# A change to a kernel

A Trainium2 kernel in raw Bass. Each change is traced through the code before it is run; then its result is given, and at the end why.

## The inputs

From the reference program:

~~~python
D_MODEL = 1024
BATCH = 1
SEQ = 256
DEPTH = 2
N_MIXERS = 2
N_HEADS = 8
HEAD_DIM = D_MODEL // N_HEADS
DIFF_HALF = HEAD_DIM // 2
MOBA_BLOCK = 256
MOBA_TOPK = 3
Q_BLOCK = 128
D_FF = -(-8 * D_MODEL // (3 * 256)) * 256
N_BUCKETS = 32
MAX_EXACT = N_BUCKETS // 2
MAX_DISTANCE = 2048
N_MOBA_LAYERS = (DEPTH + 1) // 2
N_DIFF_LAYERS = DEPTH // 2
RMS_EPS = 1e-6
NEG_INF = -1e30
DEPTH_2 = 1
N_MIXERS_2 = 3
CONF_CONV_WIDTH = 31
POOL_WINDOWS = (2, 4, 8, 16)
POOL_GROUPS = len(POOL_WINDOWS)
POOL_GROUP_DIM = D_MODEL // POOL_GROUPS
SHORT_CONV_WIDTH = 3
FFN_CONV_WIDTH = 3
D_FF_2 = 2816
LN_EPS = 1e-5
N_A = (DEPTH_2 + N_MIXERS_2 - 1) // N_MIXERS_2
N_B = (DEPTH_2 + N_MIXERS_2 - 2) // N_MIXERS_2
N_C = (DEPTH_2 + N_MIXERS_2 - 3) // N_MIXERS_2
_drawn_inputs = setup_inputs
def setup_inputs(seed=0):
    out = dict(first_inputs(seed))
    for name, value in second_inputs(seed + 1).items():
        if name != "x":
            out[name + "_2"] = value
    return out
def setup_inputs(seed=0):
    import zlib
    import numpy as np
    out = dict(_drawn_inputs(seed))
    spreads = {}
    factors = {'mod_b_2': 2.814,
     'norm_pre_mix_2': 5.671,
     'norm_post_mix_2': 6.04,
     'norm_pre_ffn_2': 4.676,
     'norm_post_ffn_2': 6.213,
     'a_pw1_b_2': 8.0,
     'a_dw_b_2': 7.641,
     'a_ln_g_2': 5.156,
     'a_ln_b_2': 8.0,
     'a_pw2_b_2': 8.0,
     'f_dw_b_2': 8.0}
    for name, (base, spread) in spreads.items():
        noise = np.random.default_rng([zlib.crc32(name.encode()), seed]).standard_normal(out[name].shape)
        drawn = base * np.exp(spread * noise) if base else spread * noise
        out[name] = __import__('jax').numpy.asarray(drawn.astype(out[name].dtype))
    for name, factor in factors.items():
        out[name] = (out[name] * factor).astype(out[name].dtype)
    return out
~~~

## The kernel

This version passes the check below. Parts that the changes do not touch are left out, as marked.

~~~python
from contextlib import ExitStack
import concourse.bass as bass
from concourse import mybir
F32 = mybir.dt.float32
F32R = mybir.dt.float32r
ALU = mybir.AluOpType
ACT = mybir.ActivationFunctionType
AX = mybir.AxisListType
P = 128
S = 256
D = 1024
H = 8
KT = D // P
TT = S // P
FT = 22
FF = FT * P
CONV = 31
NP = 13
EPS, LN_EPS = 1e-6, 1e-5
LAMBDA_INIT = 0.8 - 0.6 * 0.7408182206817179
REL = 384
BLK = 512
NBLK = 6 * D // BLK
FIRST = 2 * D // BLK
PADW = S + CONV - 1
LAST = 5
HEAD_QUARTERS = (0, 0, 1, 5, 9, 13, 17, 21, 24)
NORM, PW1B, DWB, LNG, LNB, SUB = 0, 48, 64, 72, 80, 88
FDW, ADW = 89, 89 + 8 * FT
COLS = ADW + CONV * KT
PAR_ROWS = (16, 89, 4 * FT, 4 * FT, 16 * KT, 15 * KT)
USE = {0: (0, 0, 0, 0), 1: (4, 4, 4, 4), 2: (15, 15, 15, 4), 3: (19, 19, 19, 8),
       4: (30, 30, 30, 8), 5: (34, 34, 32, 10)}
ROWS = {0: 0, 1: 8, 2: 30, 3: 38, 5: 60}
STEPS = {1: 0, 3: 22, 4: 44, 5: 52}
HEADS = {0: 0, 2: 8}
GATE_BANK = {0: 1, 1: 0, 2: 2, 3: 0, 4: 0, 5: 0}
NI_A, NI_F, NI_C = H // 2, FT // 2, KT // 2
def build(nc, x, c, rel_bias, ada_w, ada_b, norm_g, moba_w_qkv, moba_w_o, diff_w_qkv, diff_w_o,
# ... lines 40 to 43 left out
    with ExitStack() as ctx:
        def sb(name, shape, dt=F32):
            return ctx.enter_context(nc.sbuf_tensor(name, shape, dt))
        def sem(name):
            return ctx.enter_context(nc.semaphore(name))
        rel_small = nc.dram_tensor("rel_small", (H, REL), F32, kind="Internal").ap()
        raw = sb("raw", [P, 8, D])
# ... lines 51 to 54 left out
        xt_eps = sb("xt", [P, TT, D + 1])
        xs_pad = sb("xs", [P, TT, D + 1])
# ... lines 57 to 74 left out
        Y = ctx.enter_context(nc.psum_tensor("Y", [P, 4, 512], F32))
        work = ctx.enter_context(nc.psum_tensor("work", [P, 4, 512], F32))
        xt, xs = xt_eps[:, :, 0:D], xs_pad[:, :, 0:D]
# ... lines 78 to 108 left out
                at = sum(PAR_ROWS[g0:g])
                par_bank.append(Y[:, bank, at:at + PAR_ROWS[g]])
        def x_parts(s, k0, k1):
            if s == 0:
                return work[:, k0 // 2, :].rearrange("p (k n) -> p k n", k=2)
            banks, at = ((work, 0), (Y, 0), (Y, 2), (work, 2))[k0 // 2]
            at += k0 % 2
            return banks[:, at:at + k1 - k0, 0:S]
        def x_bank(s, k):
            if s == 0:
                return work[:, k // 2, (k % 2) * S:(k % 2 + 1) * S]
            return x_parts(s, k - k % 2, k - k % 2 + 2)[:, k % 2, :]
        def h_parts_before(s):
            return 4 + 5 * (s - 1) if s else 0
        mod_bank = {s: Y[:, 3, :] if s == 0 else work[:, 3, :] for s in range(6)}
        ssx, rsx = small[:, 0:2], small[:, 4:6]
        msy, rsy = small[:, 8:10], small[:, 10:12]
        ssy = sb("ssy", [P, 2 * TT])
        mhalf, eps2 = small[:, 12:13], small[:, 13:14]
        mmax, mneg = small[:, 14:18], small[:, 18:22]
        msum, mrec = small[:, 22:26], small[:, 26:30]
        lrec = small[:, 30:32]
        sso, mso, rso = small[:, 32:34], small[:, 34:36], small[:, 36:38]
        subg = small[:, 38:39]
        lamv, lame, lamf = small[:, 40:42], small[:, 42:44], small[:, 44:46]
        lneps, ln_ms, ln_rs = small[:, 48:49], small[:, 50:52], small[:, 52:54]
        ld = [sem(f"unit_loaded{u}") for u in range(8)]
        hi = [sem(f"unit_hi{u}") for u in range(8)]
        lo = [sem(f"unit_lo{u}") for u in range(8)]
        used = [sem(f"unit_multiplied{u}") for u in range(8)]
        ada_ld = [sem(f"ada_loaded{k}") for k in range(4)]
        odd_ld = [sem(f"first_odd_loaded{k}") for k in range(4)]
        gemv, first_mm, scale_done = sem("gemv_steps"), sem("first_quarters_multiplied"), sem("first_scale_done")
        acc_zero, acc_bias = sem("acc_zero"), [sem(f"acc_bias{n}") for n in range(1, 7)]
        c_loaded, par_loaded, x_loaded = sem("c_loaded"), sem("par_loaded"), sem("x_loaded")
        rel_loaded, rel_mm, rel_row = sem("rel_loaded"), sem("rel_mm"), sem("rel_row")
        rel_stored, bias_loaded = sem("rel_stored"), sem("bias_loaded")
        lam_loaded, lam_seq, lam_exp = sem("lam_loaded"), sem("lam_seq"), sem("lam_exp")
        b2_loaded, gain_loaded = sem("b2_loaded"), sem("gain_loaded")
        id_zero, consts = sem("id_zero"), sem("consts")
        par_T, cols_ready, csil_ready = sem("par_T"), sem("cols_ready"), sem("csil_ready")
        ssx_done, rsx_done = sem("ssx_done"), sem("rsx_done")
        ssy_done, msy_done, rsy_done = sem("ssy_done"), sem("msy_done"), sem("rsy_done")
        xs_ready = sem("xs_ready")
        hT, h32v, h32a, hhi, hlo = sem("hT"), sem("h32v"), sem("h32a"), sem("h_hi_done"), sem("h_lo_done")
        x_ready, y_done, y_tmp = sem("x_ready"), sem("y_done"), sem("y_tmp")
        mod_cols, mod_cols_used = sem("mod_cols"), sem("mod_cols_used")
        mod_ga, mod_gf = sem("mod_ga"), sem("mod_gf")
        mod_ga_used, mod_gf_used = sem("mod_ga_used"), sem("mod_gf_used")
        gate_done, act_done = sem("gate_done"), sem("act_done")
        ahi, alo = sem("a_hi_done"), sem("a_lo_done")
        taps_ready = sem("taps_ready")
        cv_g0, cv_g, cv_u, cv_seq = sem("cv_g0"), sem("cv_g"), sem("cv_u"), sem("cv_seq")
        q_ev, k_ev, s_mm, sb_done, mx_done = sem("q_ev"), sem("k_ev"), sem("s_mm"), sem("sb_done"), sem("mx_done")
        ng_done, ex_done, rc_done = sem("ng_done"), sem("ex_done"), sem("rc_done")
        p_done, pT_mm, pT_ev = sem("p_done"), sem("pT_mm"), sem("pT_ev")
# ... lines 165 to 175 left out
        stored = sem("stored")
        block = ctx.enter_context(nc.Block())
        def need(eng, s, v):
            if not (isinstance(v, int) and v <= 0):
                eng.wait_ge(s, v)
        def sweep(eng, peel, n, s, body):
            for i in range(peel):
                body(i, True)
            end = n - 1 if s % 2 else n
            if end - peel > 1:
                with eng.Fori(peel, end) as i:
                    body(i, True)
            elif end > peel:
                body(peel, True)
            if s % 2:
                body(n - 1, s < LAST)
        def first_raw(b, k):
            return ada_raw[:, k, :, :] if b % 2 == 0 else raw[:, 4 + k, :].rearrange("p (k n) -> p k n", k=2)
        def first_ld(b, k):
            return ada_ld[k] if b % 2 == 0 else odd_ld[k]
# ... lines 196 to 202 left out
        def _(sp):
            def load(u, n, src):
                need(sp, hi[u], n)
                need(sp, lo[u], n)
                dst = raw[:, u, :]
                if len(src.shape) == 3:
                    dst = dst.rearrange("p (k n) -> p k n", k=KT)
                sp.dma_start(dst, src).then_inc(ld[u], 16)
            def col_unit(w, at):
                return w[:, bass.ds(at, P)].rearrange("(k p) n -> p k n", p=P)
            def row_unit(w, at):
                return w[bass.ds(at, P), :]
            def unit(s, p, i, j):
                at = i * (2 * P) + j * P
                if s in (0, 2):
                    src = col_unit(qkv_w[s][0], at + p * D) if p < 3 else row_unit(o_w[s][0], at)
                elif s == 4:
                    src = col_unit(a_pw1_w_2[0], at + p * D)
                else:
                    src = col_unit(in_w[s], at + p * FF) if p < 2 else row_unit(out_w[s], at)
                load(2 * p + j, i + USE[s][p], src)
            def pw2_pair(r, p, n):
                for j in range(2):
                    load(2 * p + j, n, row_unit(a_pw2_w_2[0], (2 * r + j) * P))
            def ada_quarters(layer, b, ks):
                m8 = (b + NBLK * layer) * 8
                for k in ks:
                    need(sp, gemv, m8 + (2 * k - 6))
                    sp.dma_start(ada_raw[:, k, :, :],
                                 ada[layer][k * 2 * P:(k + 1) * 2 * P, bass.ds(b * BLK, BLK)]
                                 .rearrange("(k p) n -> p k n", p=P)).then_inc(ada_ld[k], 16)
            def first_block(b):
                for k in range(4):
                    if b > 1:
                        sp.wait_ge(gemv, 8 * (b - 2) + 2 * k + 2)
                    sp.dma_start(first_raw(b, k),
                                 ada[0][k * 2 * P:(k + 1) * 2 * P, b * BLK:(b + 1) * BLK]
                                 .rearrange("(k p) n -> p k n", p=P)).then_inc(first_ld(b, k), 16)
            def ada_block(layer, b):
                ada_quarters(layer, b, range(4))
            def units(s, slots, i, j):
                for p in slots:
                    unit(s, p, i, j)
# ... lines 246 to 307 left out
                        ffn_loads(i, 0)
                        ffn_loads(i, 1)
                    ffn_loads(NI_F, 0)
                    ffn_loads(NI_F, 1)
                    if more:
                        if s == 1:
                            units(2, (2,), 0, 0)
                            units(2, (2,), 0, 1)
                        else:
                            pw2_pair(0, 2, USE[4][2])
                            pw2_pair(1, 3, USE[4][3])
                        ada_block(s // 2 + 1, NBLK - 3)
            for t in range(TT):
                sp.wait_ge(x_ready, 2 * LAST + t + 1)
                sp.dma_start(out[0, t * P:(t + 1) * P, :], xt[:, t, :]).then_inc(stored, 16)
            sp.wait_ge(stored, 16 * TT)
        @block.gpsimd
        def _(pool):
            def row(src):
                return bass.AP(src.tensor, src.offset, [[0, P], [1, D]])
            def acc_init(n, layer, lo_c, hi_c):
                for at in range(lo_c, hi_c, D):
                    pool.memset(acc[:, at:at + D], 0.0).then_inc(acc_zero, 1)
                pool.wait_ge(acc_zero, 6 * ((n - 1) // 2) + hi_c // D)
                bias = ada_b[layer:layer + 1, lo_c:hi_c] if layer < 2 else mod_b_2[0:1, lo_c:hi_c]
                pool.dma_start(acc[0:1, lo_c:hi_c], bias).then_inc(acc_bias[n - 1], 16)
            def gains(layer):
                need(pool, x_ready, 4 * layer)
                post = ((norm_g[layer, 1], norm_g[layer, 3]) if layer < 2
                        else (norm_post_mix_2[0], norm_post_ffn_2[0]))
                for g, src in zip((Ga, Gf), post):
                    pool.dma_start(g[:], row(src)).then_inc(gain_loaded, 16)
                if layer == 2:
                    pool.dma_start(b2row, a_pw2_b_2[0:1, :]).then_inc(b2_loaded, 16)
            def rstd_y(s, t):
                c = slice(t, t + 1)
                pool.wait_ge(msy_done, 2 * s + t + 1)
                pool.tensor_tensor(rsy[:, c], msy[:, c], mhalf, ALU.pow).then_inc(rsy_done, 1)
            acc_init(1, 0, 0, 2 * D)
            pool.memset(ident[:], 0.0).then_inc(id_zero, 1)
# ... lines 348 to 352 left out
            pool.memset(eps2, 2 * EPS).then_inc(consts, 1)
            pool.memset(xt_eps[:, :, D:D + 1], (D * EPS) ** 0.5).then_inc(consts, 1)
            pool.memset(lneps, LN_EPS).then_inc(consts, 1)
            acc_init(2, 0, 2 * D, 6 * D)
            pool.wait_ge(consts, 6)
            for s in range(LAST + 1):
                for t in range(TT):
                    pool.wait_ge(ssx_done, 2 * s + t + 1)
                    pool.tensor_tensor(rsx[:, t:t + 1], ssx[:, t:t + 1], mhalf, ALU.pow).then_inc(rsx_done, 1)
                if s in (2, 4):
                    pool.wait_ge(mod_gf, s // 2)
# ... lines 364 to 380 left out
                if s == 2:
                    def head_rstd(i):
                        for at in range(2 * TT):
                            t = at % TT
                            pool.wait_ge(oss, i * 4 + at + 1)
                            pool.tensor_tensor(mso[:, t:t + 1], sso[:, t:t + 1], eps2, ALU.add).then_inc(oms, 1)
                            pool.wait_ge(oms, i * 4 + at + 1)
                            pool.tensor_tensor(rso[:, t:t + 1], mso[:, t:t + 1], mhalf, ALU.pow)\
                                .then_inc(ors, 1)
# ... lines 390 to 397 left out
        def _(pe):
            def col_product(dst, u, n, early=None, before=None):
                pe.wait_ge(lo[u], n + 1)
                for k in range(KT):
                    if early is not None and (k % 2 == 0 or early and k == 1):
                        pe.wait_ge(hlo, h_parts_before(early) + (k // 2 + 1 if early == 0 else (1, 2, 3, 0, 4, 0, 5)[k]))
                    ws = slice(k * P, (k + 1) * P)
                    for m, (w, h) in enumerate(((whi, h_hi), (whi, h_lo), (wlo, h_hi))):
                        mm = pe.matmul(dst, w[:, u, ws], h[:, k, :], start=(k == 0 and m == 0),
                                       stop=(k == KT - 1 and m == 2))
                        if before is not None and k == 0 and m == 0:
                            mm.then_inc(before, 1)
                mm.then_inc(used[u], 1)
            def row_tile(a_h, a_l, u, n, t, first=False, end=False):
# ... lines 412 to 420 left out
                else:
# ... lines 422 to 425 left out
                    if t == TT - 1:
                        mm.then_inc(used[u], 1)
            def row_product(a_h, a_l, u, n, first=False, end=False, half_way=None):
                row_tile(a_h, a_l, u, n, 0, first, end)
                if half_way:
                    half_way()
                row_tile(a_h, a_l, u, n, 1, first, end)
            def mod_columns(s, layer, b0):
                for b in range(b0, b0 + 2 * D // BLK):
                    pe.wait_ge(gemv, 8 * (NBLK * layer + b + 1))
                    for n in range(BLK // P):
                        m, at = (b - b0) * (BLK // P) + n, b * BLK + n * P
                        mm = pe.matmul(mod_bank[s][:, m:m + 1], acc[:, at:at + P], ones[:, 0:1], start=True, stop=True)
                mm.then_inc(mod_cols, 1)
            def mod_first(layer):
                pe.wait_ge(mod_gf_used, layer)
                mod_columns(2 * layer, layer, 0)
            def mod_gate_half(base, bank, f):
                return pe.matmul(work[:, bank + f, :], ones[:], acc[:, base + f * BLK:base + (f + 1) * BLK],
                                 start=True, stop=True)
            def mod_gate(base, bank, done):
                mod_gate_half(base, bank, 0)
                mod_gate_half(base, bank, 1).then_inc(done, 1)
            def mod_gate_a(layer):
                pe.wait_ge(gemv, 8 * (NBLK * layer + 6))
                mod_gate(2 * D, GATE_BANK[2 * layer], mod_ga)
            def mod_next(layer):
                pe.wait_ge(mod_ga_used, layer + 1)
                mod_columns(2 * layer + 1, layer, 3 * D // BLK)
            def mod_gate_f(layer):
                pe.wait_ge(gemv, 8 * NBLK * (layer + 1))
                mod_gate(5 * D, GATE_BANK[2 * layer + 1], mod_gf)
            def pre_norm(s):
                if s % 2:
                    pe.wait_ge(mod_ga_used, s // 2 + 1)
                need(pe, x_ready, 2 * s)
                for t in range(TT):
                    pe.wait_ge(xs_ready, 2 * s + t + 1)
                    for k in range(KT):
                        if s and t == 0 and k == KT - 1:
                            pe.wait_ge(mod_cols_used, s + 1)
                        mm = pe.transpose(x_bank(s, k)[:, t * P:(t + 1) * P], xs[:, t, k * P:(k + 1) * P], ident[:])
                        if t == TT - 1:
                            mm.then_inc(hT, 1)
            def first_columns(b):
                pe.wait_ge(first_ld(b, 0), 16 * (b // 2 + 1))
                for n in range(BLK // P):
                    m = b * (BLK // P) + n
                    for q in range(2):
                        mm = pe.matmul(mod_bank[0][:, KT + m:KT + m + 1], first_raw(b, 0)[:, q, n * P:(n + 1) * P],
                                       csil[:, q:q + 1], start=(q == 0), stop=(q == 1))
                mm.then_inc(first_mm, 1)
            def first_sums(b):
                pe.wait_ge(gemv, 8 * (b + 1))
                for n in range(BLK // P):
                    m, at = b * (BLK // P) + n, b * BLK + n * P
                    mm = pe.matmul(mod_bank[0][:, m:m + 1], acc[:, at:at + P], ones[:, 0:1], start=True, stop=True)
                if b == FIRST - 1:
                    mm.then_inc(mod_cols, 1)
            def par_columns(g):
                rows = PAR_ROWS[g]
                pe.transpose(par_bank[g], prow[0:rows, g, :], ident[0:rows, 0:rows]).then_inc(par_T, 1)
# ... lines 488 to 503 left out
            def attention(s):
                hb, rb, nb, nb3 = HEADS[s], ROWS[s], USE[s][0], USE[s][3]
                def head_out_T(T, n):
                    pe.wait_ge(osn, (T - hb) * 2 + 2)
                    pe.wait_ge(v_ev, n)
                    for t in range(TT):
                        mm = pe.transpose(work[:, 1, S + t * P:S + (t + 1) * P], osc[:, t * P:(t + 1) * P], ident[:])
                    mm.then_inc(oT_mm, 1)
                def probs_T(T, more=True):
                    pe.wait_ge(p_done, T * 2 + 2)
                    pe.wait_ge(q_ev, (T + 2 if more else T + 1))
                    for m in range(3):
                        mm = pe.transpose(work[:, 0, m * P:(m + 1) * P], pr[:, 0, m * P:(m + 1) * P], ident[:])
                    mm.then_inc(pT_mm, 1)
# ... lines 518 to 561 left out
                def w_o(i, j, first=False, end=False, half_way=None):
                    pe.wait_ge(alo, i * 2 + (rb + j + 1))
                    row_product(a_hi[:, j, :], a_lo[:, j, :], 6 + j, i + nb3, first, end, half_way)
                lag = 2 if s == 0 else 3
                def step(i, j):
                    n = i * 2 + j
                    T = n + hb
# ... lines 569 to 589 left out
                T = hb + H
# ... lines 591 to 613 left out
                def down(i, j, first=False):
                    pe.wait_ge(alo, i * 2 + (rb + j + 1))
                    row_product(a_hi[:, j, :], a_lo[:, j, :], 4 + j, i + nb2, first)
                def last_down(j, t):
                    pe.wait_ge(alo, rb + FT - 1 + j)
                    row_tile(a_hi[:, j, :], a_lo[:, j, :], 4 + j, NI_F - 1 + nb2, t, end=bool(j))
# ... lines 620 to 653 left out
            def conformer():
                nb, fb = USE[4][0], STEPS[4]
                def conv(i, j):
                    T = i * 2 + j
                    pe.wait_ge(ulo, T + 1)
                    need(pe, conv_done, T - 1)
                    for m in range(NP):
                        pe.wait_ge(diag_done, T * NP + (m + 1))
                        for n, (w, u) in enumerate(((0, u_hi), (0, u_lo), (1, u_hi))):
                            mm = pe.matmul(Y[:, j, 0:S], diag[w][:, m, :], u[:, j, m:m + S],
                                           start=(m == 0 and n == 0), stop=(m == NP - 1 and n == 2))
                        mm.then_inc(diag_used, 1)
                def mean_sum(t, first=False, end=False):
                    pe.wait_ge(conv_done, t + 1)
                    mm = pe.matmul(Y[:, 2, 0:S], ones[:], convT[:, bass.ds(t, 1), :].rearrange("p a n -> p (a n)"),
                                   start=first, stop=end)
                    if end:
                        mm.then_inc(mean_mm, 1)
# ... lines 672 to 686 left out
                def both(i, more):
                    step(i, 0)
                    step(i, 1)
# ... lines 690 to 725 left out
            for s in range(LAST + 1):
                if s:
                    pre_norm(s)
                    pe.wait_ge(x_ready, 2 * s)
                else:
                    pe.wait_ge(rel_row, 1)
# ... lines 732 to 738 left out
        @block.scalar
        def _(act):
            def prep(u, n):
                act.wait_ge(ld[u], n * 16 + 16)
                need(act, used[u], n)
                act.activation(whi[:, u, :], raw[:, u, :], ACT.Copy).then_inc(hi[u], 1)
            def pre_stats(s):
                if s == 0:
                    act.wait_ge(consts, 6)
                for t in range(TT):
                    if s == 0:
                        act.wait_ge(x_loaded, 32)
                    else:
                        act.wait_ge(x_ready, 2 * (s - 1) + t + 1)
                    act.activation(xs_pad[:, t, :], xt_eps[:, t, :], ACT.Square, scale=D ** -0.5,
                                   accum_out=ssx[:, t:t + 1]).then_inc(ssx_done, 1)
            def params(dst, src, s):
                act.dma_start(dst, src).then_inc(s, 16)
            def rows(src):
                return src.rearrange("a (r p) -> (a r) p", p=P)
            params(prow[0:8, 0, :], rows(c), c_loaded)
            params(prow[8:16, 0, :], rows(c_2), c_loaded)
            for t in range(TT):
                params(xt[:, t, :], x[0, t * P:(t + 1) * P, :], x_loaded)
            params(relt[:], rel_bias, rel_loaded)
            params(onehot, bucket_onehot, rel_loaded)
# ... lines 765 to 781 left out
            for t in range(TT):
                act.wait_ge(rsx_done, t + 1)
                act.activation(xs[:, t, :], xt[:, t, :], ACT.Copy, scale=rsx[:, t:t + 1]).then_inc(xs_ready, 1)
            at = 0
            for bank, g0, g1 in ((1, 1, 4), (2, 4, 6)):
# ... lines 787 to 792 left out
            def pre_norm(s):
                if s:
                    pre_stats(s)
                act.wait_ge(mod_cols_used, s + 1)
                def scaled(k):
                    act.wait_ge(hT, KT * s + k + 1)
                    bank = x_bank(s, k)
                    act.activation(bank, bank, ACT.Identity, scale=colA[:, k:k + 1],
                                   bias=colB[:, k:k + 1]).then_inc(h32a, 1)
                def high(k0, k1, by_v, by_a):
                    need(act, h32v, h_parts_before(s) + by_v)
                    need(act, h32a, (4 + 3 * (s - 1) if s else 0) + by_a)
                    act.activation(h_hi[:, k0:k1, :], x_parts(s, k0, k1), ACT.Copy).then_inc(hhi, 1)
                if s == 0:
                    scaled(2)
                    scaled(3)
                    high(0, 2, 2, 0)
                    high(2, 4, 2, 2)
                    scaled(6)
                    scaled(7)
                    high(4, 6, 4, 2)
                    high(6, 8, 4, 4)
                else:
                    high(0, 1, 1, 0)
                    scaled(2)
                    high(1, 2, 2, 0)
                    high(2, 4, 3, 1)
                    scaled(5)
                    high(4, 6, 4, 2)
                    scaled(6)
                    high(6, 8, 5, 3)
            def post_norm(s, u, n):
                for t in range(TT):
                    for f in range(2):
                        b = 2 * t + f
                        if b < 3:
                            act.wait_ge(y_done, 3 * s + b + 1)
                        else:
                            act.wait_ge(used[u], n + 1)
                        act.activation(xs[:, t, f * 512:(f + 1) * 512], Y[:, b, :], ACT.Square, scale=D ** -0.5,
                                       accum_out=ssy[:, b:b + 1]).then_inc(ssy_done, 1)
            def attention(s):
                hb, rb, nb, nb3 = HEADS[s], ROWS[s], USE[s][0], USE[s][3]
                ne = 2 if s == 0 else 4
                def probs_T(T):
                    act.wait_ge(pT_mm, T + 1)
                    need(act, pv_mm, T)
                    act.activation(pT, work[:, 0, 0:3 * P], ACT.Copy).then_inc(pT_ev, 1)
                def out_hi(i, j):
                    if s == 0:
                        act.wait_ge(pv_mm, i * 2 + (hb + j + 1))
                        src, by = work[:, 3, 0:S], 1.0
                    else:
                        act.wait_ge(oT_mm, i * 2 + (j + 1))
                        src, by = work[:, 1, S:2 * S], subg
                    need(act, used[6 + j], i + nb3)
                    act.activation(a_hi[:, j, :], src, ACT.Copy, scale=by).then_inc(ahi, 1)
                def squares(T):
                    act.wait_ge(ocp, T - hb + 1)
                    for t in range(TT):
                        need(act, oT_mm, T - hb)
                        act.activation(osc[:, t * P:(t + 1) * P], oraw[:, t * P:(t + 1) * P], ACT.Square,
                                       scale=0.125, accum_out=sso[:, t:t + 1]).then_inc(oss, 1)
                def step(i, j):
                    n = i * 2 + j
                    T = n + hb
# ... lines 859 to 898 left out
                T = hb + H
# ... lines 900 to 906 left out
            def gated(s):
                rb, fb, nb, nb2 = ROWS[s], STEPS[s], USE[s][0], USE[s][2]
                gate = gate_of[s]
                def step(i, j, more):
                    start = isinstance(i, int) and i == 0
                    F = i * 2 + (fb + j)
# ... lines 913 to 937 left out
                def both(i, more):
                    step(i, 0, more)
                    step(i, 1, more)
                sweep(act, 1, NI_F, s, both)
            def conformer():
# ... lines 943 to 949 left out
                def step(i, j, more):
                    start = isinstance(i, int) and i == 0
                    T = i * 2 + j
                    F = T + fb
# ... lines 954 to 973 left out
                def both(i, more):
                    step(i, 0, more)
                    step(i, 1, more)
# ... lines 977 to 1025 left out
        def _(dve):
            def prep(u, n):
                dve.wait_ge(hi[u], n + 1)
                dve.tensor_tensor(wlo[:, u, :], raw[:, u, :], whi[:, u, :].bitcast(F32),
                                  ALU.subtract).then_inc(lo[u], 1)
            def gemv_step(layer, b, q):
                k, m = q // 2, b + NBLK * layer
                if q % 2 == 0:
                    dve.wait_ge(ada_ld[k], (m - FIRST // 2) * 16 + 16)
                if q:
                    dve.wait_ge(gemv, m * 8 + q)
                at = acc[:, bass.ds(b * BLK, BLK)]
                ccol = (8 if layer == 2 else 0) + q
                dve.scalar_tensor_tensor(at, ada_raw[:, k, q % 2, :], csil[:, ccol:ccol + 1], at,
                                         ALU.mult, ALU.add).then_inc(gemv, 1)
            def first_step(b, q):
                q0 = 0 if b < FIRST // 2 else 2
                if q % 2 == 0:
                    dve.wait_ge(first_ld(b, q // 2), 16 * (b // 2 + 1))
                if q > q0:
                    dve.wait_ge(gemv, b * 8 + q)
                at = acc[:, b * BLK:(b + 1) * BLK]
                dve.scalar_tensor_tensor(at, first_raw(b, q // 2)[:, q % 2, :], csil[:, q:q + 1], at,
                                         ALU.mult, ALU.add).then_inc(gemv, 1 + q0 if q == q0 else 1)
            def gemv_start(n):
                dve.wait_ge(acc_bias[n - 1], 16)
            def columns(s):
                dve.wait_ge(mod_cols, s + 1)
                dve.wait_ge(cols_ready, 2)
                scale = mod_bank[s][:, KT:2 * KT]
                if s == 0:
                    dve.tensor_copy(first_scale[:], mod_bank[0][:, 2 * KT:3 * KT]).then_inc(scale_done, 1)
                    dve.wait_ge(scale_done, 1)
                    dve.tensor_tensor(first_scale[:], first_scale[:], scale, ALU.add).then_inc(scale_done, 1)
                    dve.wait_ge(scale_done, 2)
                    scale = first_scale[:]
                dve.scalar_tensor_tensor(colA[:], scale, 1.0,
                                         cols[:, NORM + KT * s:NORM + KT * (s + 1)], ALU.add, ALU.mult)
                dve.tensor_copy(colB[:], mod_bank[s][:, 0:KT]).then_inc(mod_cols_used, 1)
            def pre_norm(s):
                if s:
                    for t in range(TT):
                        dve.wait_ge(rsx_done, 2 * s + t + 1)
                        dve.tensor_scalar(xs[:, t, :], xt[:, t, :], rsx[:, t:t + 1], None,
                                          ALU.mult).then_inc(xs_ready, 1)
                        if t == 0:
                            columns(s)
                else:
                    columns(s)
                dve.wait_ge(mod_cols_used, s + 1)
                def scaled(k):
                    dve.wait_ge(hT, KT * s + k + 1)
                    bank = x_bank(s, k)
                    dve.tensor_scalar(bank, bank, colA[:, k:k + 1], colB[:, k:k + 1], ALU.mult,
                                      ALU.add).then_inc(h32v, 1)
                def low(k0, k1, n):
                    dve.wait_ge(hhi, h_parts_before(s) + n)
                    dve.tensor_tensor(h_lo[:, k0:k1, :], x_parts(s, k0, k1), h_hi[:, k0:k1, :].bitcast(F32),
                                      ALU.subtract).then_inc(hlo, 1)
                if s == 0:
                    for k in (0, 1, 4, 5):
                        scaled(k)
                    for p in range(4):
                        low(2 * p, 2 * p + 2, p + 1)
                else:
                    scaled(0)
                    scaled(1)
                    low(0, 1, 1)
                    scaled(3)
                    low(1, 2, 2)
                    scaled(4)
                    low(2, 4, 3)
                    scaled(7)
                    low(4, 6, 4)
                    low(6, 8, 5)
            gemv_start(1)
            dve.wait_ge(csil_ready, 1)
            for b in range(FIRST):
                for q in range(0 if b < FIRST // 2 else 2, KT):
                    first_step(b, q)
                if b == 1:
                    dve.wait_ge(rel_mm, 1)
                    dve.tensor_tensor(relrow, Y[0:H, 0, 0:REL], relrow, ALU.add).then_inc(rel_row, 1)
            prep(0, 0)
            def gate_a(s):
                dve.wait_ge(mod_ga, s // 2 + 1)
                dve.wait_ge(gain_loaded, 32 * (s // 2 + 1))
                b = GATE_BANK[s]
                dve.tensor_tensor(Ga[:], work[:, b:b + 2, :].rearrange("p a b -> p (a b)"), Ga[:],
                                  ALU.mult).then_inc(mod_ga_used, 1)
            def gate_f(s):
                dve.wait_ge(mod_gf, s // 2 + 1)
                b = GATE_BANK[s]
                dve.tensor_tensor(Gf[:], work[:, b:b + 2, :].rearrange("p a b -> p (a b)"), Gf[:],
                                  ALU.mult).then_inc(mod_gf_used, 1)
            def post_norm(s):
# ... lines 1122 to 1124 left out
                    dve.wait_ge(x_loaded, 32)
                for t in range(TT):
                    for f in range(2):
                        b, fs = 2 * t + f, slice(f * 512, (f + 1) * 512)
                        dve.wait_ge(ssy_done, 4 * s + b + 1)
                        if f:
                            dve.scalar_tensor_tensor(msy[:, t:t + 1], ssy[:, b - 1:b], EPS, ssy[:, b:b + 1], ALU.add,
                                                     ALU.add).then_inc(msy_done, 1)
                        dve.tensor_tensor(Y[:, b, :], Y[:, b, :], G[:, fs], ALU.mult).then_inc(y_tmp, 1)
                    dve.wait_ge(y_tmp, 4 * s + 2 * t + 2)
                    dve.wait_ge(rsy_done, 2 * s + t + 1)
                    yG = Y[:, 2 * t:2 * t + 2, :].rearrange("p f n -> p (f n)")
                    dve.scalar_tensor_tensor(xt[:, t, :], yG, rsy[:, t:t + 1], xt[:, t, :], ALU.mult,
                                             ALU.add).then_inc(x_ready, 1)
            def attention(s):
                hb, rb, nb, nb3 = HEADS[s], ROWS[s], USE[s][0], USE[s][3]
                def out_lo(i, j):
                    R = i * 2 + (rb + j)
                    dve.wait_ge(ahi, R + 1)
                    high = a_hi[:, j, :].bitcast(F32)
                    if s == 0:
                        dve.tensor_tensor(a_lo[:, j, :], work[:, 3, 0:S], high, ALU.subtract).then_inc(alo, 1)
                    else:
                        dve.scalar_tensor_tensor(a_lo[:, j, :], work[:, 1, S:2 * S], subg, high, ALU.mult,
                                                 ALU.subtract).then_inc(alo, 1)
                def copy_out(T):
                    dve.wait_ge(pv_mm, T + 1)
                    dve.tensor_copy(oraw, work[:, 1, 0:S]).then_inc(ocp, 1)
                def norm_out(T):
                    for t in range(TT):
                        dve.wait_ge(ors, (T - hb) * 2 + (t + 1))
                        dve.wait_ge(ocp, T - hb + 1)
                        dve.tensor_scalar(osc[:, t * P:(t + 1) * P], oraw[:, t * P:(t + 1) * P],
                                          rso[:, t:t + 1], None, ALU.mult).then_inc(osn, 1)
                def softmax(T, h, biased, between):
                    ng = 1 if s == 0 else 2
# ... lines 1161 to 1163 left out
                    for g in range(ng):
                        dve.scalar_tensor_tensor(pr[:, g, ::-1], work[:, 2 + g, 3 * P - 1::-1], scale_of[s],
                                                 head_bias[:, bass.ds(h, 1), :].rearrange("p a n -> p (a n)"),
                                                 ALU.mult, ALU.add).then_inc(sb_done, 1)
                    if biased:
                        biased()
# ... lines 1170 to 1200 left out
                    def sums(m0, m1):
                        for m in range(m0, m1):
                            gemv_step(0, FIRST + m // KT, m % KT)
                    def between():
                        if n:
                            out_lo((n - 1) // 2, 1 - j)
                        if not last:
                            prep(j, i + (nb + 1))
                            prep(2 + j, i + (nb + 1))
# ... lines 1210 to 1217 left out
                def second_attention_step(i, j):
                    n = i * 2 + j
                    T = n + hb
                    last = n == H - 1
                    def between():
                        if not last:
                            if n == 2:
                                prep(6, nb3)
                            prep(j, i + (nb + 1))
                            if n != 1:
                                prep(2 + j, i + (nb + 1))
                        if n:
                            norm_out(T - 1)
# ... lines 1231 to 1254 left out
                T = hb + H
# ... lines 1256 to 1282 left out
            def gated(s):
# ... lines 1284 to 1286 left out
                def step(i, j, more):
                    start = isinstance(i, int) and i == 0
                    t1 = i * 2 + (j + 1)
                    F = i * 2 + (fb + j)
                    def sums(q):
                        if s == 5:
                            if isinstance(i, int) and 1 <= i <= 4 and q % 2 == 0:
                                gemv_step(2, NBLK - 2 + (i - 1) // 2, (i - 1) % 2 * 4 + 2 * j + q // 2)
                        elif isinstance(i, int) and i < 2:
                            gemv_step(s // 2, NBLK - 2 + i, 4 * j + q)
                        else:
                            gemv_step(s // 2 + 1, i - 2, 4 * j + q)
                    def low():
                        dve.wait_ge(ahi, i * 2 + (rb + j + 1))
                        dve.wait_ge(act_done, F + 1)
                        dve.tensor_tensor(a_lo[:, j, :], act32[:, j, :], a_hi[:, j, :].bitcast(F32),
                                          ALU.subtract).then_inc(alo, 1)
# ... lines 1304 to 1315 left out
                    if s == 5:
# ... lines 1317 to 1320 left out
                        dve.scalar_tensor_tensor(gt[:, 1:S], g[:, 0:S - 1], taps[:, j, 2:3], gt[:, 1:S],
                                                 ALU.mult, ALU.add).then_inc(cv_seq, 1)
                        lead = start and j == 0
                        if more and not lead:
# ... lines 1325 to 1327 left out
                        dve.scalar_tensor_tensor(gt[:, 2:S], g[:, 0:S - 2], taps[:, j, 0:1], gt[:, 2:S],
                                                 ALU.mult, ALU.add).then_inc(cv_g, 1)
                        dve.wait_ge(used[2 + j], i + (nb + 1))
                        dve.tensor_scalar(ut, u[:, 0:S], taps[:, j, 5:6], taps[:, j, 7:8], ALU.mult,
                                          ALU.add).then_inc(cv_seq, 1)
                        dve.wait_ge(cv_seq, n + 2)
                        dve.scalar_tensor_tensor(ut[:, 1:S], u[:, 0:S - 1], taps[:, j, 3:4], ut[:, 1:S],
                                                 ALU.mult, ALU.add).then_inc(cv_seq, 1)
                        dve.wait_ge(cv_seq, n + 3)
                        dve.scalar_tensor_tensor(ut[:, 2:S], u[:, 0:S - 2], taps[:, j, 1:2], ut[:, 2:S],
                                                 ALU.mult, ALU.add).then_inc(cv_u, 1)
                        dve.wait_ge(cv_u, t1)
                        dve.wait_ge(gate_done, F + 1)
# ... lines 1341 to 1344 left out
                        sums(3)
                    else:
                        if more:
                            prep(j, i + (nb + 1))
                        if not late_sums:
                            sums(2)
                        dve.wait_ge(used[2 + j], i + (nb + 1))
                        dve.wait_ge(gate_done, F + 1)
                        dve.tensor_tensor(act32[:, j, :], work[:, 2 * j + 1, 0:S], gate[:, j, :],
                                          ALU.mult).then_inc(act_done, 1)
                        if last:
                            low()
                        if more:
                            prep(2 + j, i + (nb + 1))
                        if not late_sums:
                            sums(3)
                    if s == 5 or not last:
                        low()
                    if late_sums:
                        for q in range(4):
                            sums(q)
                    if s == 5 and lead:
                        prep(j, i + (nb + 1))
                        prep(2 + j, i + (nb + 1))
                def both(i, more):
                    step(i, 0, more)
                    step(i, 1, more)
                    if isinstance(i, int) and i == 1 and s < 5:
                        gemv_start(s + 2)
# ... lines 1374 to 1376 left out
            def conformer():
# ... lines 1378 to 1386 left out
                def combine(i, j):
                    T = i * 2 + j
                    dve.wait_ge(diag_used, T * NP + NP)
                    dve.wait_ge(part_done, T + 1)
                    dve.tensor_tensor(convT[:, bass.ds(T, 1), :].rearrange("p a n -> p (a n)"),
                                      Y[:, j, 0:S], part[:, j, :], ALU.add).then_inc(conv_done, 1)
                def channel_taps(T, j):
                    dve.tensor_scalar(taps[:, j, 0:CONV].rearrange("p (c t) -> p c t", t=1),
                                      adw[:, :, bass.ds(T, 1)], 1.0, None, ALU.mult).then_inc(taps_ready, 1)
                    dve.tensor_scalar(taps[:, j, CONV:CONV + 3].rearrange("p (c t) -> p c t", t=1),
                                      bias[:, :, bass.ds(T, 1)], 1.0, None, ALU.mult).then_inc(taps_ready, 1)
                    need(dve, diag_done, T * NP - NP)
                    dve.tensor_scalar(taps[:, j, 36:36 + 2 * NP].rearrange("p (t w c) -> p t w c", t=1, w=2),
                                      tap_parts[:, bass.ds(T, 1), :, :], 1.0, None, ALU.mult).then_inc(taps_ready, 1)
                def step(i, j, more):
                    start = isinstance(i, int) and i == 0
                    last = isinstance(i, int) and i == NI_C - 1
                    T = i * 2 + j
                    F = T + fb
# ... lines 1406 to 1412 left out
                    dve.scalar_tensor_tensor(u[:, CONV - 1:PADW], work[:, 2 * j, 0:S], taps[:, j, 31:32],
                                             gate[:, j, :], ALU.add, ALU.mult).then_inc(act_done, 1)
                    if more:
                        prep(2 + j, i + (nb + 1))
# ... lines 1417 to 1441 left out
                def both(i, more):
                    step(i, 0, more)
                    step(i, 1, more)
# ... lines 1445 to 1451 left out
                for r in range(4):
                    pair = convT[:, 2 * r:2 * r + 2, :]
                    dve.scalar_tensor_tensor(pair, Y[:, 2, 0:S].unsqueeze(1).broadcast_to([P, 2, S]), -1.0 / D, pair,
                                             ALU.mult, ALU.add).then_inc(d_done, 1)
                for n in range(2):
                    dve.wait_ge(sq_done, 2 * n + 2)
                    first, second = ln_squares[2 * n:2 * n + 2]
                    dve.tensor_tensor(first, first, second, ALU.add).then_inc(fold_done, 1)
                dve.wait_ge(fold_done, 2)
                dve.tensor_tensor(ln_squares[0], ln_squares[0], ln_squares[2], ALU.add).then_inc(fold_done, 1)
                prep(1, NI_C + nb)
                prep(6, USE[4][3])
# ... lines 1464 to 1468 left out
                def scale_group(n):
                    hs = slice(groups[n][0], groups[n][-1] + 1)
                    rows = len(groups[n])
                    dve.tensor_tensor(convT[:, hs, :], convT[:, hs, :],
                                      work[:, 3, 0:S].unsqueeze(1).broadcast_to([P, rows, S]),
                                      ALU.mult).then_inc(z_done, 1)
                def low_group(n):
                    hs = slice(groups[n][0], groups[n][-1] + 1)
                    dve.wait_ge(p_hi, n + 1)
                    dve.tensor_tensor(h_lo[:, hs, :], convT[:, hs, :], h_hi[:, hs, :].bitcast(F32),
                                      ALU.subtract).then_inc(p_lo, 1)
# ... lines 1480 to 1495 left out
                for q in range(KT):
                    gemv_step(2, NBLK - 3, q)
            for s in range(LAST + 1):
                pre_norm(s)
                if s == 0:
                    for u in (2, 1, 3):
                        prep(u, 0)
                if s in (1, 3):
                    prep(1, USE[s][0])
                    prep(3, USE[s][1])
                    prep(5, USE[s][2])
                else:
                    for j in range(2):
                        prep(4 + j, USE[s][2])
                if s in (0, 2):
                    if s == 0:
                        dve.wait_ge(bias_loaded, 32)
                        gemv_start(2)
                    else:
                        lam_and_gain()
                    attention(s)
                    post_norm(s)
                elif s == 4:
                    conformer()
                    post_norm(s)
# ... lines 1521 to 1536 left out
_INS = ["x", "c", "rel_bias", "ada_w", "ada_b", "norm_g", "moba_w_qkv", "moba_w_o", "diff_w_qkv",
# ... lines 1538 to 1541 left out
def kernel(**inputs):
# ... lines 1543 to 1549 left out
    for name, a in given.items():
        arrays[f"in_{name}"] = a
        args.append(nc.dram_tensor(f"in_{name}", a.shape, mybir.dt.from_np(a.dtype), kind="ExternalInput").ap())
    out = nc.dram_tensor("out", (1, S, D), F32, kind="ExternalOutput").ap()
# ... lines 1554 to 1557 left out
~~~

## The check

Each version is built for the chip and then run in the instruction-level simulator with its race detector on. The run must end, and the outputs must be finite and agree with the reference within bounds. A version can fail by a data race, a semaphore race, a deadlock, NaN or inf, wrong values, a read of memory that it has not written, or a refusal by the build. The simulator fills memory that was never written with NaN and refuses most reads of bytes that still belong to an earlier tile.

## Change 1, to the kernel above

~~~diff
--- before.py
+++ after.py
@@ -118,12 +118,14 @@
             if s == 0:
                 return work[:, k // 2, (k % 2) * S:(k % 2 + 1) * S]
             return x_parts(s, k - k % 2, k - k % 2 + 2)[:, k % 2, :]
+        def xs_parts_before(s):
+            return 2 + 3 * (s - 1) if s else 0
         def h_parts_before(s):
             return 4 + 5 * (s - 1) if s else 0
         mod_bank = {s: Y[:, 3, :] if s == 0 else work[:, 3, :] for s in range(6)}
         ssx, rsx = small[:, 0:2], small[:, 4:6]
         msy, rsy = small[:, 8:10], small[:, 10:12]
-        ssy = sb("ssy", [P, 2 * TT])
+        ssy, ssh = sb("ssy", [P, 2 * TT]), sb("ssh", [P, 2])
         mhalf, eps2 = small[:, 12:13], small[:, 13:14]
         mmax, mneg = small[:, 14:18], small[:, 18:22]
         msum, mrec = small[:, 22:26], small[:, 26:30]
@@ -149,7 +151,7 @@
         par_T, cols_ready, csil_ready = sem("par_T"), sem("cols_ready"), sem("csil_ready")
         ssx_done, rsx_done = sem("ssx_done"), sem("rsx_done")
         ssy_done, msy_done, rsy_done = sem("ssy_done"), sem("msy_done"), sem("rsy_done")
-        xs_ready = sem("xs_ready")
+        xs_ready, x_half, ssh_done = sem("xs_ready"), sem("x_half_ready"), sem("ssh_done")
         hT, h32v, h32a, hhi, hlo = sem("hT"), sem("h32v"), sem("h32a"), sem("h_hi_done"), sem("h_lo_done")
         x_ready, y_done, y_tmp = sem("x_ready"), sem("y_done"), sem("y_tmp")
         mod_cols, mod_cols_used = sem("mod_cols"), sem("mod_cols_used")
@@ -317,10 +319,11 @@
                             pw2_pair(0, 2, USE[4][2])
                             pw2_pair(1, 3, USE[4][3])
                         ada_block(s // 2 + 1, NBLK - 3)
-            for t in range(TT):
-                sp.wait_ge(x_ready, 2 * LAST + t + 1)
-                sp.dma_start(out[0, t * P:(t + 1) * P, :], xt[:, t, :]).then_inc(stored, 16)
-            sp.wait_ge(stored, 16 * TT)
+            for t, a, b, done, n in ((0, 0, D, x_ready, 2 * LAST + 1), (1, 0, 512, x_half, LAST + 1),
+                                     (1, 512, D, x_ready, 2 * LAST + 2)):
+                sp.wait_ge(done, n)
+                sp.dma_start(out[0, t * P:(t + 1) * P, a:b], xt[:, t, a:b]).then_inc(stored, 16)
+            sp.wait_ge(stored, 16 * 3)
         @block.gpsimd
         def _(pool):
             def row(src):
@@ -460,8 +463,10 @@
                     pe.wait_ge(mod_ga_used, s // 2 + 1)
                 need(pe, x_ready, 2 * s)
                 for t in range(TT):
-                    pe.wait_ge(xs_ready, 2 * s + t + 1)
+                    pe.wait_ge(xs_ready, xs_parts_before(s) + t + 1)
                     for k in range(KT):
+                        if s and t and k == KT // 2:
+                            pe.wait_ge(xs_ready, xs_parts_before(s) + 3)
                         if s and t == 0 and k == KT - 1:
                             pe.wait_ge(mod_cols_used, s + 1)
                         mm = pe.transpose(x_bank(s, k)[:, t * P:(t + 1) * P], xs[:, t, k * P:(k + 1) * P], ident[:])
@@ -748,8 +753,16 @@
                 for t in range(TT):
                     if s == 0:
                         act.wait_ge(x_loaded, 32)
+                    elif t:
+                        act.wait_ge(x_half, s)
+                        act.activation(xs[:, t, 0:512], xt[:, t, 0:512], ACT.Square, scale=D ** -0.5,
+                                       accum_out=ssh[:, 0:1]).then_inc(ssh_done, 1)
+                        act.wait_ge(x_ready, 2 * s)
+                        act.activation(xs_pad[:, t, 512:D + 1], xt_eps[:, t, 512:D + 1], ACT.Square, scale=D ** -0.5,
+                                       accum_out=ssh[:, 1:2]).then_inc(ssh_done, 1)
+                        return
                     else:
-                        act.wait_ge(x_ready, 2 * (s - 1) + t + 1)
+                        act.wait_ge(x_ready, 2 * s - 1)
                     act.activation(xs_pad[:, t, :], xt_eps[:, t, :], ACT.Square, scale=D ** -0.5,
                                    accum_out=ssx[:, t:t + 1]).then_inc(ssx_done, 1)
             def params(dst, src, s):
@@ -1064,12 +1077,14 @@
                 dve.tensor_copy(colB[:], mod_bank[s][:, 0:KT]).then_inc(mod_cols_used, 1)
             def pre_norm(s):
                 if s:
-                    for t in range(TT):
-                        dve.wait_ge(rsx_done, 2 * s + t + 1)
-                        dve.tensor_scalar(xs[:, t, :], xt[:, t, :], rsx[:, t:t + 1], None,
-                                          ALU.mult).then_inc(xs_ready, 1)
-                        if t == 0:
-                            columns(s)
+                    dve.wait_ge(rsx_done, 2 * s + 1)
+                    dve.tensor_scalar(xs[:, 0, :], xt[:, 0, :], rsx[:, 0:1], None, ALU.mult).then_inc(xs_ready, 1)
+                    columns(s)
+                    dve.wait_ge(ssh_done, 2 * s)
+                    dve.tensor_tensor(ssx[:, 1:2], ssh[:, 0:1], ssh[:, 1:2], ALU.add).then_inc(ssx_done, 1)
+                    dve.wait_ge(rsx_done, 2 * s + 2)
+                    for a, b in ((0, 512), (512, D)):
+                        dve.tensor_scalar(xs[:, 1, a:b], xt[:, 1, a:b], rsx[:, 1:2], None, ALU.mult).then_inc(xs_ready, 1)
                 else:
                     columns(s)
                 dve.wait_ge(mod_cols_used, s + 1)
@@ -1134,8 +1149,9 @@
                     dve.wait_ge(y_tmp, 4 * s + 2 * t + 2)
                     dve.wait_ge(rsy_done, 2 * s + t + 1)
                     yG = Y[:, 2 * t:2 * t + 2, :].rearrange("p f n -> p (f n)")
-                    dve.scalar_tensor_tensor(xt[:, t, :], yG, rsy[:, t:t + 1], xt[:, t, :], ALU.mult,
-                                             ALU.add).then_inc(x_ready, 1)
+                    for a, b, done in ((0, D, x_ready),) if t == 0 else ((0, 512, x_half), (512, D, x_ready)):
+                        dve.scalar_tensor_tensor(xt[:, t, a:b], yG[:, a:b], rsy[:, t:t + 1], xt[:, t, a:b], ALU.mult,
+                                                 ALU.add).then_inc(done, 1)
             def attention(s):
                 hb, rb, nb, nb3 = HEADS[s], ROWS[s], USE[s][0], USE[s][3]
                 def out_lo(i, j):
@@ -1354,7 +1370,7 @@
                                           ALU.mult).then_inc(act_done, 1)
                         if last:
                             low()
-                        if more:
+                        elif more:
                             prep(2 + j, i + (nb + 1))
                         if not late_sums:
                             sums(3)
@@ -1505,6 +1521,8 @@
                     prep(3, USE[s][1])
                     prep(5, USE[s][2])
                 else:
+                    if s:
+                        prep(3, USE[s][1])
                     for j in range(2):
                         prep(4 + j, USE[s][2])
                 if s in (0, 2):
~~~

### Trace

1. The hunks in order.
- Helper `xs_parts_before(s)`: 0 for s = 0, then 2 + 3(s-1). New SBUF tensor `ssh` [P, 2].
- New semaphores `x_half` and `ssh_done`.
- SP tail: three stores instead of two, with a final `stored` of 48.
- PE `pre_norm`: new `xs_ready` thresholds and an extra wait at k == 4 of t = 1.
- ACT `pre_stats`: for s > 0 and t = 1, the square runs in two halves into `ssh[:, 0:1]` and `ssh[:, 1:2]`, then returns.
- DVE `pre_norm`: adds the `ssh` columns into `ssx[:, 1:2]` and scales `xs[:, 1, :]` in two halves.
- DVE `post_norm`: the t = 1 update of `xt` is split over Y banks 2 and 3, incrementing `x_half` and then `x_ready`.
- DVE `gated`: `if more` becomes `elif more`, so the trip with `last` no longer does `prep(2 + j, ...)`.
- DVE main loop: `prep(3, USE[s][1])` is added for s = 2 and s = 4.

2. Do the `x_ready` counts stay the same? For t = 0 the tuple is `((0, D, x_ready),)`, one increment. For t = 1 the `(512, D, x_ready)` piece gives one. That is two per s, so every old threshold (2s on PE, `4 * layer` on Pool, 12 on SP) keeps its meaning. `x_half` gets one per s: 1 after s = 0, and 6 after s = 5. ACT waits `x_half >= s` in `pre_stats(s)`, and SP waits `LAST + 1` = 6. Both are exact.

3. Does `x_ready = 2s` still cover the first half? PE transposes for s > 0 write k = 4 and 5 into Y banks 2 and 3. The first half reads Y bank 2 but increments only `x_half`; PE waits `need(pe, x_ready, 2 * s)`. The Trainium skill gives VectorE a strict FIFO queue, and says that a next op which is not held may start earlier, so a same-engine read after write needs a wait. This case is different: a later instruction's completion stands in for an earlier one's. A second line also covers it: the t = 1 path to transposes with k >= 4 needs `xs_ready`, but the t = 0 transposes of k = 4 need only part one of it. Part one needs `rsx_done >= 2s + 1`, which depends only on the t = 0 update. The order for bank 2 therefore rests on DVE finishing in order. `columns` relies on the same property: the `colA` write carries no increment, and ACT reads `colA` behind `mod_cols_used` on the following copy. The final instruction covers 512 columns after another of 512 columns on one FIFO pipeline, so it ends later.

4. Is `xt` read too early by ACT? The first half reads `xt[:, 1, 0:512]` after `x_half >= s`; for s = 1 that is the increment of s = 0's first half. The second reads columns 512 to D after `x_ready >= 2s`. Column D is the constant `(D * EPS) ** 0.5`, written once by Pool. The squares divided by D sum to the mean, and the pad adds EPS once, as the full-row form does. The junk output `xs[:, 1, :]` has the same owner as before.

5. Who writes `ssh` before it is read? For s = 1, ACT makes two `ssh_done` increments and DVE waits `2 * s` = 2; s = 3 waits 6 and s = 5 waits 10, all exact totals. At s + 1 ACT overwrites `ssh` only after `x_half >= s + 1`, and DVE raises that in `post_norm(s)`, long after Pool has used the sum (`rsx_done >= 2s + 2`). Both accumulators are written before the first read.

6. Now `ssx_done` has two writers. Can Pool's wait for 2s + 1 be met by the wrong one? At s = 1, ACT gives count 3 for t = 0. DVE gives count 4 only after `dve.wait_ge(rsx_done, 2 * s + 1)` = 3, which Pool raises after it has seen 3. The next ACT increment (5) comes after `x_ready >= 3`, which DVE raises in `post_norm(1)`, behind `rsx_done >= 4`. The increments form one chain, so no two can swap. The rewrite of `ssx[:, 1:2]` also follows Pool's previous read through the same chain.

7. `xs_ready` by count: s = 0 gives 2 from ACT, and each later s gives 3 from DVE.
- s = 1: PE waits 3 for t = 0, 4 for t = 1 at k = 0, and 5 at k = 4.
- s = 2: 6, 7, 8.
- s = 5: `xs_parts_before` is 14, so 15, 16, 17; DVE's total is 2 + 15 = 17.

Columns 0 to 511 serve k = 0 to 3, and 512 to 1023 serve k = 4 to 7. DVE writes `xs[:, 1]` after both ACT squares, since `ssh_done` precedes the sum.

8. Could the later sum close a cycle? DVE now does `columns(s)` before `ssx_done` reaches 2s + 2, so Pool's t = 1 `rsx` waits behind `mod_cols`. PE issues its mod columns from `gemv` and gate semaphores. The printed `mod_columns`, `mod_next` and `mod_first` wait on `gemv`, `mod_ga_used` or `mod_gf_used`, never on `rsx_done`. The `acc_bias` that these `gemv` steps need is awaited by DVE in an earlier `gemv_start`. PE's `mod_cols_used` wait at t = 0, k = 7 is fed by `columns`, which needs no transpose of this s. No cycle appears in the printed waits.

9. The output stores: t = 0 waits `x_ready >= 11`; t = 1 waits `x_half >= 6` for columns 0 to 511 and `x_ready >= 12` for the rest. The three slices tile the rows, and no later write to `xt` exists. `stored` is awaited only at the full 48, so mixed increments cannot satisfy an intermediate wait.

10. The prep that goes away: in `gated` for s = 1, the final trip has i = 10 and j = 1, and the old `prep(3, 10 + 4 + 1)` is `prep(3, 15)`. `USE[2][1]` is 15. For s = 3 the old call is `prep(3, 10 + 19 + 1)` = 30, and `USE[4][1]` is 30. The new call uses exactly these numbers. The line defining `last` in `gated` is left out. If it held for j = 0 too, slot 2 would lose a prep; the printed lines do not decide that. The early `low()` and the single replacement for slot 3 agree with the j = 1 reading.

11. Does delaying `prep(3, ...)` past `pre_norm` block anyone needed by `pre_norm`? SP waits `lo[3]` only to reload slot 3 with use 16 (or 31), and the units and ada block printed before that attention or conformer phase sit ahead of it. PE waits `lo[3]` in `col_product` only after its own `pre_norm`. ACT's next write of `whi[:, 3]` needs `used[3] >= 16`, and that comes only after PE has consumed `lo[3]`. `raw[:, 3]` is held by SP's `need(sp, lo[u], n)`. No reader gets stale data and no wait turns circular.

12. Legality and size: `ssh` adds 8 bytes per partition, the change takes two more semaphores, and the new DVE add takes [P, 1] SBUF operands starting in one quadrant. The split updates read Y as their only PSUM tensor, and Pool still touches SBUF only.

13. Weighing: counts, chains and replacement preps agree. The riskiest new access is PE's write into Y bank 2 at k = 4 against the first-half update. It is closed by `need(pe, x_ready, 2 * s)` with DVE's ordered completion. Remaining doubt lies in the unseen `last` and any unseen aliases of slot 3. The forecast is a pass.

Verdict before the run: it passes the check (chance of passing: 83 in 100).

### Result

The version failed with a data race.

~~~text
RaceCondition: Single-core race (core 0)
READ(raw) without proper synchronization with prior op WRITE(raw) that updates unit_loaded3 to 576, but this READ only waited on unit_loaded3 >= 560. The prior op is SDMA packets on HWDGE queue of SP (qSPDynamicHW) engines 0,1,2,3,4,5,6,7,8,9,10,11,12,13,14,15 (#367 on engine 0).
Prior Instruction I-882 :  SP DMACopy wait:S[unit_lo3]>=35 out=[dt.float32@raw_set+3072:[[8192, 128], [128, 8], [1, 128]]] in=[dt.float32@in_f_up_w_2_set+3200:[[5632, 128], [720896, 8], [1, 128]]] queue=qSPDynamicHW mode=Copy oob_is_err=True cce_op=AluOpType.bypass single_packet=False ant_dge_precooked=True  update:S[unit_loaded3]+=16
Current Instruction I-8994 : DVE TensorTensor wait:S[unit_hi3]>=35 out=[dt.float32r@wlo_set+3072:[[8192, 128], [1, 1024]]] in=[dt.float32@raw_set+3072:[[8192, 128], [1, 1024]], dt.float32@whi_set+3072:[[8192, 128], [1, 1024]]] op=AluOpType.subtract  update:S[unit_lo3]++1
~~~

## Trying a fix

The DVE read is a prep of slot 3 that waits unit_hi3>=35, so it is prep(3, 34), use 34, covered by unit_loaded3 >= 560. The SP load waits unit_lo3>=35 and raises unit_loaded3 to 576: use 35 already fills the slot, so unit_lo3 had reached 35 before this read. Use 34 is prepared twice. In the DVE main loop the added `if s:` stands in the `else` of `if s in (1, 3):`, which takes s = 2, 4 and also 5; step 1 counted only 2 and 4. USE[5][1] is 34. Only the final gated trips of s = 1 and 3 gave up a prep. The first prep of use 34 likely lies in a left-out conformer line, beside the printed `prep(1, NI_C + nb)`, also 34. A repair can confine the new call to s = 2 and 4.

~~~diff
--- before.py
+++ after.py
@@ -1522,5 +1522,5 @@
                     prep(5, USE[s][2])
                 else:
-                    if s:
+                    if s in (2, 4):
                         prep(3, USE[s][1])
                     for j in range(2):
~~~

Slot 3 now gets each use once: 15 and 30 moved past pre_norm, 34 left to its old place, so unit_lo3 no longer runs ahead of the reads. The message arose at s = 5, after two moved preps had run, which speaks against a wrong reading of `last`. The patch adds no count or space. What remains untested is the end of s = 5, with the three final stores and their x_half threshold of 6; those counts agree. Chance of passing: 91 in 100.

The patched version passed the check.

The run confirms that slot 3 needed no new prep at s = 5, and the three final stores now pass too; the patched version was not run on a chip. The patch cures the fault, adds no wait and keeps every other line of the change, including both moved preps. No hunk was tested alone. That the earlier prep of use 34 lies in the conformer remains a guess at left-out lines.

## Why change 1 failed

The rule comes from the code: `lo[u]` is SP's permission to overwrite `raw[:, u, :]`, so each use needs exactly one prep on DVE. Before the change slot 3 had one prep per use, and its `lo` increment followed the last read. On a chip the repeated subtraction could leave in `wlo` new weights minus the old high part, with `lo[3]` one ahead for later loads and matmuls.

The trace in hindsight. Step 1 recorded the new call as "added for s = 2 and s = 4", while the diff says `if s:` in the branch taken by s = 0, 2, 4 and 5. Step 10 inherited that reading and matched `prep(3, 15)` and `prep(3, 30)` against the removed calls. A third call has no removed partner, since s = 5 follows the conformer, not a `gated` trip. The old `else` had no slot 3 prep, yet the old kernel passed, so s = 5 already had one.

Step 11 then claimed that `raw[:, 3]` is held by SP's `need(sp, lo[u], n)`. That wait is met after the first prep of a use, so it cannot protect a second read. Its "No reader gets stale data" fails for that reason, and step 13's "replacement preps agree" fails because of the unpaired third call.

Step 3 inferred completion in order from a strict FIFO queue. The patched version keeps those lines and passes, so they did not cause this failure.

To carry over. When a slot's prep is moved into a branch of a stage loop, list every stage value that enters the branch and pair each new call with one removed call. An unpaired call can read the buffer after the slot's release count has already let the next load overwrite it.
